# A change to a kernel

A Trainium2 kernel in raw Bass. Each change is traced through the code before it is run; then its result is given, and at the end why.

## The inputs

From the reference program:

~~~python
D_MODEL = 2048
BATCH = 1
SEQ = 128
DEPTH = 1
DEC_BATCH = 1
DEC_SEQ = 512
PAST_LEN = 128
GRID_W = 64
D_RNN = 1024
RNN_BLOCKS = 8
RNN_BS = D_RNN // RNN_BLOCKS
CONV_W = 4
CONV_LEFT = 2
LRU_C = 8.0
N_HEADS = 8
HD = 64
VD = 2 * HD
QK_W = N_HEADS * 2 * HD
ATT_W = N_HEADS * VD
Q_BLOCK = 128
ROPE_BASE = 10000.0
ROPE_AXIS_DIM = HD // 2
N_EXPERTS = 16
D_EXPERT = 1024
EC_FACTOR = 2
EPS = 1e-6
IN_COLS = 2 * D_RNN + 2 * QK_W + ATT_W + 2 * D_MODEL
SPLITS = (D_RNN, 2 * D_RNN, 2 * D_RNN + QK_W, 2 * D_RNN + 2 * QK_W, 2 * D_RNN + 2 * QK_W + ATT_W)
kernel_name = 'hybrid_diffusion_rglru_diffattn_ec'
~~~

The reference program's inputs, by name, type and shape:

~~~text
x_prompt: float32 [1, 128, 2048]
x_sample: float32 [1, 512, 2048]
cache_k: float32 [1, 1, 128, 8, 128]
cache_v: float32 [1, 1, 128, 8, 128]
state_rnn: float32 [1, 1, 2, 1024]
c: float32 [1, 2048]
c_ctx: float32 [2048]
w_mod: float32 [1, 2048, 12288]
b_mod: float32 [1, 12288]
g_pre1: float32 [1, 2048]
g_post1: float32 [1, 2048]
g_pre2: float32 [1, 2048]
g_post2: float32 [1, 2048]
w_in: float32 [1, 2048, 9216]
conv_w: float32 [1, 4, 1024]
conv_b: float32 [1, 1024]
lru_wr: float32 [1, 2, 8, 128, 128]
lru_br: float32 [1, 2, 1024]
lru_wi: float32 [1, 2, 8, 128, 128]
lru_bi: float32 [1, 2, 1024]
lru_lam: float32 [1, 2, 1024]
lam_q1: float32 [1, 64]
lam_k1: float32 [1, 64]
lam_q2: float32 [1, 64]
lam_k2: float32 [1, 64]
g_sub: float32 [1, 128]
w_a_out: float32 [1, 1024, 2048]
w_b_out: float32 [1, 1024, 2048]
w_o: float32 [1, 2048, 2048]
w_router: float32 [1, 2048, 16]
w_e_gate: float32 [1, 16, 2048, 1024]
w_e_up: float32 [1, 16, 2048, 1024]
w_e_down: float32 [1, 16, 1024, 2048]
~~~

## The kernel

This version passes the check below. Parts that the changes do not touch are left out, as marked.

~~~python
from contextlib import ExitStack
import numpy as np
import concourse.bass as bass
from concourse import mybir
F32 = mybir.dt.float32
F32R = mybir.dt.float32r
U32 = mybir.dt.uint32
ALU = mybir.AluOpType
ACT = mybir.ActivationFunctionType
AX = mybir.AxisListType
P = 128
D = 2048
N_LAT, N_CTX = 512, 128
N_TOK = N_LAT + N_CTX
TT = N_TOK // P
HALF = N_TOK // 2
KT = D // P
# ... lines 18 to 22 left out
NE = 16
D_EXP = 1024
CAP_LAT, CAP_CTX = 2 * N_LAT // NE, 2 * N_CTX // NE
CAP = CAP_LAT + CAP_CTX
# ... lines 27 to 35 left out
NSLOT = 8
# ... lines 37 to 63 left out
    def done(self, ins):
        ins.then_inc(self.sem, 1)
        self.n += 1
    def settle(self):
        self.eng.wait_ge(self.sem, self.n + self.off)
# ... lines 69 to 73 left out
def trunk(nc, a, out_ctx, out_lat, out_k, out_v, out_state):
    ctx = ExitStack()
    with ctx:
        base = -(-nc.sbuf_base // 64) * 64
        top = {"at": base}
        def at(name, shape, dt, offset):
            size = int(np.prod(shape[1:])) * 4
            assert offset % 32 == 0 and offset + size <= nc.sbuf_usable_end, (name, offset, size)
            return nc.alloc_sbuf_tensor_at(name, shape, dt, offset=offset)
# ... lines 83 to 96 left out
        ra, rb = area(KT * N_TOK * 4), area(KT * N_TOK * 4)
        hi = at("hi", [P, KT, N_TOK], F32R, ra)
        lo = at("lo", [P, KT, N_TOK], F32R, rb)
# ... lines 100 to 103 left out
        misc = at("misc", [P, 32], F32, area(128))
        stats = at("stats", [P, 64], F32, area(256))
        state_col = at("state_col", [P, 2 * NB], F32, area(64))
        eps_col, lam_col, gsub_col, ones_col = (misc[:, i:i + 1] for i in range(4))
# ... lines 108 to 118 left out
        zT = at("zT", [P, KT, N_TOK], F32, rb)
        x_in = at("x_in", [P, TT, D], F32, ra)
        xT = at("xT", [P, KT, N_TOK], F32, rb)
        A = place(s0, [("m_row0", [4, D], F32), ("m_row1", [4, D], F32), ("junk0", [P, D], F32),
# ... lines 123 to 141 left out
        C = place(s0, [("rope", [P, 2, N_LAT], F32), ("k_turn", [P, N_LAT], F32), ("q_turn", [P, N_LAT], F32),
# ... lines 143 to 157 left out
        lg = misc[:, 8:24]
        G = place(s0 + KT * N_TOK * 4, [("gate", [P, 2, 2, N_TOK], F32), ("mix_b", [P, N_TOK], F32)])
        t_out = at("t_out", [P, TT, D], F32, s0)
        late = s0 + TT * UB + 6016
        VL = at("vec_rows2", [P, 2, D], F32, late)
        NA, NB_ = 3 * P, 2 * P
        hiB = at("hiB", [P, KT, NB_], F32R, ra)
        hiA = at("hiA", [P, KT, NA], F32R, ra + KT * NB_ * 4)
        loA = at("loA", [P, KT, NA], F32R, rb)
        loB = at("loB", [P, KT, NB_], F32R, rb + KT * NA * 4)
# ... lines 168 to 173 stand in the diff
        rcols = at("rcols", [P, 64], F32, prm_at)
        rbias = at("rbias", [P, 2, NE], F32, prm_at + 256)
        T = place(s0 + TT * D * 4, [("aff", [P, 16], F32), ("affT", [NE, N_TOK], F32), ("vals", [NE, CAP], F32),
                                    ("idx", [NE, CAP], U32), ("idx_f", [NE, CAP], F32), ("wr", [P, KT, NE], F32),
                                    ("swr", [P, KT, NE], F32),
                                    ("sm", [P, 8], F32), ("sidx", [P, 1], U32),
                                    ("val_t", [P, NE], F32), ("idx_t", [P, NE], U32),
                                    ("val_e", [P, 1], F32), ("idx_e", [P, 1], U32)])
        vals_a = at("vals_a", [NE, CAP_LAT], F32, PLACED["wr"])
        idx_a = at("idx_a", [NE, CAP_LAT], U32, PLACED["wr"] + 256)
        idxf_a = at("idxf_a", [NE, CAP_LAT], F32, PLACED["wr"] + 512)
        pick = at("pick", [NE, CAP_LAT], F32, PLACED["wr"] + 768)
        rrows = at("rrows", [64, P], F32, PLACED["affT"])
        bias_in = at("bias_in", [P, 2, KT, NE], F32, s0 + 2048)
        bias_sum = at("bias_sum", [P, 2, NE], F32, s0 + 2048 + 2 * KT * NE * 4)
        assert ra == split_at + 2 * NHL * UB
# ... lines 190 to 197 left out
        raw2_at = rb + 2 * UB
        assert eb + 35840 <= raw2_at
        raw2 = at("raw2", [P, 3, D], F32, raw2_at)
        assert raw2_at + 3 * UB <= rb + KT * N_TOK * 4
        raw3 = at("raw3", [P, D], F32, late)
        Z = place(ra, [("f", [P, TT, D], F32)])
        junk2 = at("junk2", [P, D], F32, rb)
        G2 = at("G2", [P, 2, D], F32, raw_at)
        assert PLACED["idx_e"] + 64 <= late, PLACED["idx_e"] - s0 - TT * UB
        state_rows = at("state_rows", [2 * NB, P], F32, rb + UB)
        ps = ctx.enter_context(nc.psum_tensor("ps", [P, 8, 512], F32))
# ... lines 209 to 213 left out
        d_h2 = dram("d_h2", [N_TOK, D])
# ... lines 215 to 221 left out
        pool_own, dve_own, act_own = sem("pool_own"), sem("dve_own"), sem("act_own")
        par_loaded, x_loaded = sem("par_loaded"), [sem("x_loaded0"), sem("x_loaded1")]
        S = {n: sem(n) for n in (
# ... lines 225 to 239 left out
            "vrow_loaded", "vec_ready", "vec_stored", "vec_lat_loaded", "shift_loaded", "vec_ctx_loaded",
            "xt_loaded0", "xt_loaded1", "x2_ready", "x2_sqrt", "h2_ready",
            "h2_stored0", "h2_stored1", "x2T_done", "x2T_taken", "logit_done", "logit_max", "logit_exp",
            "aff_ready", "affT_done",
            "affT_taken", "top_ready", "topT_done", "wr_loaded",
            "idx_ready", "gathered", "xsT_done", "xs_hi_done", "xs_lo_done", "silu_done", "up_half", "hid_done", "hidT_done",
# ... lines 246 to 267 left out
        def split_hi(act, quad, j, fine=False):
# ... lines 269 to 271 left out
            for p in range(2 if fine else 1):
                act.wait_ge(halves_used, 2 * u + (p + 1 if fine else 2))
                s = half_of(p) if fine else slice(0, D)
                act.activation(w_hi[:, j % NHL, s], raw[:, j, s], ACT.Copy).then_inc(hi_ready, 1 if fine else 2)
# ... lines 276 to 290 left out
        def exp_split_hi(act, e, k):
            first = isinstance(e, int) and e == 0 and k < NEH
            act.wait_ge(raw_loaded[k % NSLOT], exp_loads(e, k))
            act.wait_ge(halves_used, used(Q_EXP * NRAW) if first else 2 * exp_unit(e, k))
            act.activation(we_hi[:, k % NEH, :], raw_slot(k), ACT.Copy).then_inc(hi_ready, 2)
# ... lines 296 to 304 left out
        def tile_hi(act, m):
            act.wait_ge(raw_loaded[m % NRAW], (m // NRAW + 1) * INC)
            for p in range(2):
                if 2 * m + p > 1:
                    act.wait_ge(halves_used, 2 * m + p - 1)
                act.activation(mod_w(m)[0][:, half_of(p)], raw[:, m % NRAW, half_of(p)], ACT.Copy).then_inc(hi_ready, 1)
# ... lines 311 to 341 left out
        def _(sp):
            def load(quad, j, parts):
                sp.wait_ge(lo_ready, 2 * (quad * NRAW + j + 1))
                for dst, src in parts:
                    sp.dma_start(dst, src).then_inc(raw_loaded[j], INC // 2)
# ... lines 347 to 361 left out
            with sp.Fori(0, 2) as c:
# ... lines 363 to 365 left out
            def mod_tiles(g, n):
                for k in range(MOD_FROM[n], MOD_FROM[n] + MOD_TILES[n]):
                    if k >= NMOD:
                        wait(sp, "mod_used", g * KT + k + 1 - NMOD)
                    else:
                        wait(sp, "mod_used", g * KT)
                        if g:
                            sp.wait_ge(S["mod_summed"], g)
                    sp.dma_start(mod_raw[:, k % NMOD, :], w_mod[k * P:(k + 1) * P, (g + 2) * D:(g + 3) * D]
# ... lines 375 to 381 left out
            with sp.Fori(1, 8) as i:
# ... lines 383 to 389 left out
            sp.wait_ge(halves_used, used(Q_AB * 4))
            sp.wait_ge(S["y_stored"], NB * 16)
            for i in range(2):
                ks = slice(4 * i, 4 * i + 4)
                sp.dma_start(zT[:, ks, :], zs[:, ks, :]).then_inc(S[f"z_loaded{i}"], 16)
            sp.wait_ge(S["z_loaded0"], 16)
            sp.wait_ge(S["o_stored"], (NH - 1) * 16)
            sp.dma_start(zT[:, NB:KT - 1, :], zs[:, NB:KT - 1, :]).then_inc(S["z_loaded0"], 16)
            sp.wait_ge(S["z_loaded1"], 16)
            sp.wait_ge(S["o_stored"], NH * 16)
            sp.dma_start(zT[:, KT - 1, :], zs[:, KT - 1, :]).then_inc(S["z_loaded1"], 16)
            with sp.Fori(1, 4) as i:
# ... lines 402 to 408 left out
            sp.wait_ge(phase, 4 * 4)
            for i, v in enumerate((2, 3)):
                sp.dma_start(VL[:, i, :], row(d_vec[v:v + 1, :])).then_inc(S["vec_lat_loaded"], 16)
            sp.dma_start(T["wr"][:], a["w_router"][0].rearrange("(k p) e -> p k e", p=P)
                         ).then_inc(S["wr_loaded"], 16)
            for v in range(2):
                sp.dma_start(rrows[16 * v:16 * v + 16, :], d_vec[v, :].rearrange("(r p) -> r p", p=P)
                             ).then_inc(S["wr_loaded"], 16)
                sp.dma_start(rrows[32 + 16 * v:48 + 16 * v, :], d_mod[v, 3 * D:4 * D].rearrange("(r p) -> r p", p=P)
# ... lines 418 to 425 left out
            def expert(e):
                for k in range(UNITS):
                    u, first = exp_unit(e, k), isinstance(e, int) and k < NSLOT
                    if not first:
                        sp.wait_ge(lo_ready, 2 * u - 6)
                    elif k < NRAW:
                        sp.wait_ge(lo_ready, 2 * u + 2)
                    elif k == 4:
                        sp.wait_ge(halves_used, used(Q_EXP * 4))
                    elif k == 6:
# ... lines 436 to 441 stand in the diff
                    else:
                        src = wd[bass.ds(e * D_EXP + (k - KT) * P, P), :]
                    sp.dma_start(raw_slot(k), src).then_inc(raw_loaded[k % NSLOT], 16)
            expert(0)
            with sp.Fori(1, NE) as e:
                expert(e)
            for v in range(2):
                sp.wait_ge(lo_ready, 2 * NRAW + 2 * (exp_unit(NE - 1, KT + v) + 1))
                sp.dma_start(G2[:, v, :], row(d_vec[4 + v:5 + v, :])).then_inc(S["g2_loaded"], 16)
        @block.gpsimd
        def _(pool):
# ... lines 453 to 473 left out
            for dst, src in loads:
                pool.dma_start(dst, src).then_inc(par_loaded, 16)
            pool.memset(A["zero"][:], 0.0).then_inc(pool_own, 1)
            pool.wait_ge(pool_own, 1)
# ... lines 478 to 501 left out
            def load_head(h):
# ... lines 503 to 507 left out
                for name, _, n, ready in turns:
                    pool.dma_start(C[name][:], d_proj[bass.ds((h + n) * P, P), :]).then_inc(S[ready], 16)
# ... lines 510 to 513 left out
                for _, turned, n, ready in turns:
                    for r in range(0, P, HD // 2):
                        pool.dma_start(C[turned][r:r + HD // 2, :],
                                       d_proj[bass.ds((h + n) * P + (r ^ (HD // 2)), HD // 2), 0:N_LAT]).then_inc(S[ready], 16)
# ... lines 518 to 555 left out
            for i, (g, gain) in enumerate(((4, "g_pre2"), (2, "g_post1"), (5, "g_post2"))):
                for v in range(2):
                    sl = slice(32 * i + 16 * v, 32 * i + 16 * v + 16)
# ... lines 559 to 575 left out
            change(pool, 4, False)
            def x_tile(q):
                t = ORDER[q]
                src = a["x_sample"][0][t * P:(t + 1) * P, :] if t < TT - 1 else a["x_prompt"][0]
                pool.dma_start(x_t[:, q % 2, :], src).then_inc(S[f"xt_loaded{q % 2}"], 16)
            def bcast(x):
                return x.to_broadcast([P, D])
            pool.wait_ge(halves_used, used((Q_O + 4) * 4))
            x_tile(0)
            pool.dma_start(shift[:], bcast(d_mod[1:2, 3 * D:4 * D])).then_inc(S["vec_ctx_loaded"], 16)
# ... lines 586 to 593 stand in the diff
                pool.wait_ge(S["h2_ready"], q + 1)
# ... lines 595 to 601 stand in the diff
                pool.wait_ge(S["idx_ready"], e + 1)
                plain()
                pool.indirect_dma_start(E["xs"][0:CAP, :], None, d_h2,
                                        bass.IndirectOffsetOnAxis(T["idx_e"][0:CAP, 0:1], 0)
                                        ).then_inc(S["gathered"], 16)
            def scatter(e):
                wait(pool, "ye_ready", 2 * e + 2)
                plain()
                pool.indirect_dma_start(d_f, bass.IndirectOffsetOnAxis(T["sidx"][0:CAP, 0:1], 0), E["ye"][0:CAP, :],
                                        None, compute_op=ALU.add).then_inc(S["scattered"], 16)
                stored("scattered", (e + 1) * 16, "ye_free")
            gather(0)
            with pool.Fori(0, NE - 1) as e:
                gather(e + 1)
                scatter(e)
            scatter(NE - 1)
            change(pool, 5, False)
        @block.scalar
        def _(act):
# ... lines 621 to 623 left out
            for dst, src in ((r1[0:16, :], a["c"][0]), (r1[16:32, :], a["c_ctx"])):
                act.dma_start(dst, src.rearrange("(r p) -> r p", p=P)).then_inc(S["c_loaded"], 16)
            act.dma_start(ident[:], a["ident"]).then_inc(S["c_loaded"], 16)
            act.wait_ge(S["const_set"], 1)
            act.activation(misc[:, 4:5], eps_col, ACT.Silu)
# ... lines 629 to 631 left out
            act.activation(c_hl[:, :, 0:2], A["sc"][:].rearrange("p (v k) -> p k v", v=2), ACT.Copy).then_inc(S["c_act"], 1)
            tile_hi(act, 0)
            def square(t):
                act.wait_ge(x_loaded[t % 2], (t // 2 + 1) * 16)
                own.settle()
                own.done(act.activation(A["junk0"][:], x_in[:, t, :], ACT.Square, accum_out=stats[:, t:t + 1]))
                own.settle()
                act.activation(stats[:, 8 + t:9 + t], stats[:, t:t + 1], ACT.Sqrt, bias=eps_col, scale=1.0 / D
                               ).then_inc(S["sqrt_x"], 1)
            def take_x(t):
                for kq in (0, 2):
                    act.wait_ge(S["x_turned"], 4 * t + kq + 1)
                    act.activation(xT[:, 4 * kq:4 * kq + 4, t * P:(t + 1) * P],
                                   ps[:, 4 + kq, :].rearrange("p (k n) -> p k n", k=4), ACT.Copy
                                   ).then_inc(S["xt_act"], 1)
            def tokens(k):
                for v, s in ((0, slice(0, N_LAT)), (1, slice(N_LAT, N_TOK))):
                    own.done(act.activation(xT[:, k, s], xT[:, k, s], ACT.Identity, scale=A["A1"][:, v, k:k + 1],
                                            bias=A["cols3"][:, 32 * v + k:32 * v + k + 1]))
                own.settle()
                act.activation(hi[:, k, :], xT[:, k, :], ACT.Copy).then_inc(S["tok_hi"], 1)
            def mod_half(g):
                act.wait_ge(halves_used, used((Q_MOD + g * 4 + 4) * 4))
                act.activation(A[f"m_row{g}"][:, 1024:2048].rearrange("p (b n) -> p b n", b=2), ps[0:4, 2:4, :], ACT.Copy
# ... lines 656 to 680 left out
            act.activation(A["lams"][0:1, 2:4], A["lams"][0:1, 0:2], ACT.Exp).then_inc(S["small_act"], 1)
            act.wait_ge(S["small_dve"], 2)
            act.activation(A["sp_b"][:], A["sp_a"][:], ACT.Exp, scale=-1.0).then_inc(S["small_act"], 1)
            for kq in range(4):
                split_hi(act, Q_V + 1, kq + 1)
            for u in range(32):
# ... lines 687 to 689 left out
                act.activation(stage[:, u % 2, 0:HALF], ps[:, 5, 0:HALF], ACT.Copy).then_inc(S["in_taken"], 1)
                act.wait_ge(halves_used, used(u + Q_IN * 4 + 1))
                act.activation(stage[:, u % 2, HALF:N_TOK], ps[:, 6, 0:HALF], ACT.Copy).then_inc(S["in_taken"], 1)
                if u % 8 == 6:
                    wait(act, "mod_used", (u // 8 + 1) * KT)
                    act.activation(acc_hi[:], mod_acc[:], ACT.Copy).then_inc(S["mod_hi"], 1)
            change(act, 2)
            att = C["att"]
            with act.Fori(0, NH) as h:
                def take(j, half):
# ... lines 700 to 704 left out
                    act.activation(C["g_stage"][:, j % 2, half * HALF:(half + 1) * HALF], ps[:, 5 + half, 0:HALF],
                                   ACT.Copy).then_inc(S["gate_taken"], 1)
                def lru_gates(d):
                    act.wait_ge(S["lru_mm"], h * 2 + d + 1)
                    for i, dst in ((0, "lr"), (1, "li")):
                        act.activation(halves(L[f"{dst}{d}"][:]), ps[:, 2 * i:2 * i + 2, 0:HALF], ACT.Sigmoid,
                                       bias=C["prm"][:, (BR, BI)[i] + d:(BR, BI)[i] + d + 1]).then_inc(S["lru_sig"], 1)
# ... lines 712 to 721 left out
                def exps(qt):
# ... lines 723 to 727 left out
                    for c in range(2):
                        if qt < TT - 1:
                            dst, src = halves(C["probs"][:, qt % 2, c, :]), ps[:, 2 * c:2 * c + 2, 0:HALF]
                        else:
                            dst, src = C["probs"][:, qt % 2, c, 0:P], ps[:, 2 * c, 0:P]
                        i = 4 * (qt % 2) + c
                        act.activation(dst, src, ACT.Exp, scale=ATT_SCALE, bias=att[:, i:i + 1],
                                       accum_out=att[:, 8 + i:9 + i]).then_inc(S["score_exp"], 1)
                def take_T(qt):
# ... lines 737 to 739 left out
                    if qt < TT - 1:
                        act.activation(C["pT"][:, 0:4, qt * P:(qt + 1) * P],
                                       ps[:, 4, :].rearrange("p (k n) -> p k n", k=4), ACT.Copy)
                        act.activation(C["pT"][:, 4, qt * P:(qt + 1) * P], ps[:, 7, 0:P], ACT.Copy
                                       ).then_inc(S["pdT_taken"], 1)
                    else:
                        act.activation(C["pT_ctx"][:], ps[:, 4, 0:P], ACT.Copy).then_inc(S["pdT_taken"], 1)
# ... lines 747 to 777 left out
                for b, s in ((0, slice(0, N_LAT)), (1, slice(N_LAT, N_TOK))):
# ... lines 779 to 782 left out
                for b, s in ((2, slice(0, N_LAT)), (3, slice(N_LAT, N_TOK))):
                    last = act.activation(rsd[:, s], ps[:, b, 0:s.stop - s.start], ACT.Sqrt, bias=eps_col)
                last.then_inc(S["ms_sqrt"], 1)
            def branch(k):
# ... lines 787 to 790 left out
                act.activation(hi[:, k, :], zT[:, k, :], ACT.Copy).then_inc(S["split_in_hi"], 1)
# ... lines 792 to 802 left out
            for x, cols in ((hiA, slice(NB_, N_TOK)), (hiB, slice(0, NB_))):
                for k in range(KT):
                    act.activation(x[:, k, :], mix[:, k, cols], ACT.Copy).then_inc(S["split_in_hi"], 1)
            def squares(ps_, c):
                b, n = o_banks(ps_, c)
                for i in range(n):
# ... lines 809 to 814 left out
                    act.activation((junk_a, junk_b)[ps_][:], ps[:, b + i, :], ACT.Square,
                                   accum_out=stats[:, 16 + 4 * t + c:17 + 4 * t + c]).then_inc(S["o_squared"], 1)
            def first_root(ps_):
                wait(act, "rs1_sum", ps_ + 1)
                sl = (slice(42, 45), slice(40, 42))[ps_]
                act.activation(stats[:, sl], stats[:, sl], ACT.Sqrt, bias=eps_col, scale=1.0 / D
                               ).then_inc(S["rs1_sqrt"], 1)
            def square(q):
                t = ORDER[q]
                act.wait_ge(S["x2_ready"], q + 1)
                if q >= 2:
                    act.wait_ge(S[f"h2_stored{q % 2}"], q // 2 * 16)
                own.done(act.activation(h2[:, q % 2, :], t_out[:, t, :], ACT.Square, accum_out=stats[:, 48 + t:49 + t]))
                own.settle()
# ... lines 829 to 843 stand in the diff
                act.activation(T["aff"][:], lg, ACT.Exp, bias=T["sm"][:, 1:2],
                               accum_out=T["sm"][:, 2:3]).then_inc(S["logit_exp"], 1)
            for c in range(4):
                for kq in range(4):
                    split_hi(act, Q_O + c, kq + 1)
                squares(0, c)
            first_root(0)
            for c in range(4):
                for kq in range(4):
                    if c < 3 or kq < 3:
                        split_hi(act, Q_O + 4 + c, kq + 1)
                    if c < 3:
# ... lines 856 to 858 left out
                            take_x2(c, (4, 5, 4, 5))
                        if kq == 3:
                            exp_logits(c)
                if c < 3:
                    act.wait_ge(S["logit_done"], c + 1)
                else:
                    act.activation(misc[:, 4:5], eps_col, ACT.Sqrt)
                squares(1, c)
            first_root(1)
            square(3)
# ... lines 869 to 876 stand in the diff
            def take_xs(e, par):
                b = 4 * par
                act.wait_ge(S["xsT_done"], 2 * e + 1)
                act.activation(xs_hi[:, 0:12, :].rearrange("p (b k) n -> p b (k n)", b=2), ps[:, b + 1:b + 3, 0:6 * CAP],
                               ACT.Copy).then_inc(S["xs_hi_done"], 1)
                act.wait_ge(S["xsT_done"], 2 * e + 2)
                act.activation(xs_hi[:, 12:16, :].rearrange("p k n -> p (k n)"), ps[:, b + 3, 0:4 * CAP],
                               ACT.Copy).then_inc(S["xs_hi_done"], 1)
            def expert(e, par, last):
                a_, b_ = 4 * par, 4 - 4 * par
                for k in range(NEH, UNITS + (0 if last else NEH)):
# ... lines 888 to 895 left out
                    if k == 17:
                        for h in range(2):
                            act.wait_ge(S["hidT_done"], 2 * e + h + 1)
                            act.activation(hid_hi[:, 4 * h:4 * h + 4, :].rearrange("p k n -> p (k n)"),
                                           ps[:, (a_, b_)[h], 0:4 * CAP], ACT.Copy).then_inc(S["hidT_hi"], 1)
# ... lines 901 to 904 left out
                act.activation(E["ye"][0:CAP, 0:1024].rearrange("p (b n) -> p b n", b=2), ps[0:CAP, a_:a_ + 2, :],
                               ACT.Identity, scale=T["val_e"][0:CAP, :]).then_inc(S["ye_ready"], 1)
            take_xs(0, 0)
            with act.Fori(0, NE // 2 - 1) as i:
                expert(2 * i, 0, False)
                expert(2 * i + 1, 1, False)
            expert(NE - 2, 0, False)
            expert(NE - 1, 1, True)
# ... lines 913 to 915 left out
            for t in range(TT):
# ... lines 917 to 919 left out
                own.done(act.activation(junk2[:], Z["f"][:, t, :], ACT.Square, accum_out=stats[:, t:t + 1]))
                own.settle()
                act.activation(stats[:, 8 + t:9 + t], stats[:, t:t + 1], ACT.Sqrt, bias=eps_col, scale=1.0 / D
                               ).then_inc(S["f_sqrt"], 1)
            for t in range(TT):
                wait(act, "y_done", t + 1)
                dst = out_lat[0, t * P:(t + 1) * P, :] if t < TT - 1 else out_ctx[0]
                act.dma_start(dst, Z["f"][:, t, :]).then_inc(S["y_out"], 16)
# ... lines 928 to 933 left out
        def _(dve):
# ... lines 935 to 937 left out
            TS, TTn, STT = dve.tensor_scalar, dve.tensor_tensor, dve.scalar_tensor_tensor
            dve.memset(eps_col, EPS)
# ... lines 940 to 952 left out
            def norm_diagonal(t):
                dve.wait_ge(S["sqrt_x"], t + 1)
                own.done(dve.reciprocal(stats[:, 16 + t:17 + t], stats[:, 8 + t:9 + t]))
                own.settle()
                TS(A["diag"][:, t % 2, :], ident[:], stats[:, 16 + t:17 + t], None, ALU.mult).then_inc(S["xn_ready"], 1)
# ... lines 958 to 962 left out
            def mod_columns(g, h):
# ... lines 964 to 966 left out
                dst = A["cols3"][:].rearrange("p (v n) -> p v n", v=2)[:, :, n:n + 8]
# ... lines 968 to 970 left out
                if g:
                    own.settle()
                    STT(A["A1"][:, :, 8 * h:8 * h + 8], dst, 1.0, A["cols_b"][:, None, 8 * h:8 * h + 8].to_broadcast([P, 2, 8]),
                        ALU.add, ALU.mult).then_inc(S["a1_ready"], 1)
# ... lines 975 to 1020 left out
            dve.tensor_reduce(A["lams"][0:1, 0:2], A["lamp"][:], AX.X, ALU.add).then_inc(S["small_dve"], 1)
# ... lines 1022 to 1024 left out
            TS(A["lams"][0:1, 5:6], A["lams"][0:1, 4:5], LAM_INIT, None, ALU.add).then_inc(S["lam_val"], 1)
# ... lines 1026 to 1086 left out
            def mod_row2(g):
                dve.wait_ge(S["b_loaded"], (g + 1) * 16)
                m = m_row2[:].rearrange("p (b n) -> p b n", b=4)
                TTn(m, ps[0:2, 0:4, :], m, ALU.add).then_inc(S["m_row_ready"], 1)
# ... lines 1091 to 1128 left out
            def head(h, final):
                split_lo(dve, Q_GATE + h, 1)
                dve.wait_ge(S["rope_loaded"], 16)
                def rotate(i, x, turned, loaded, dst):
# ... lines 1133 to 1135 left out
                    dve.tensor_copy(dst[:, N_LAT:], x[:, N_LAT:]).then_inc(S["qk_ready"], 1)
                    dve.wait_ge(S["rot_read"], h * 2 + i + 1)
                    own.settle()
                    TTn(dst[:, 0:N_LAT], x[:, 0:N_LAT], turned[:], ALU.add).then_inc(S["qk_ready"], 1)
# ... lines 1140 to 1145 left out
                def lru_square(d):
# ... lines 1147 to 1150 left out
                    STT(ld, ld, 1.0, lr, ALU.add, ALU.mult).then_inc(S["lru_q"], 1)
# ... lines 1152 to 1182 left out
                def row_max(qt):
# ... lines 1184 to 1189 left out
                    TS(att[:, i:i + 2], att[:, 16:18], -ATT_SCALE, None, ALU.mult).then_inc(S["score_max"], 1)
                def differ(qt):
# ... lines 1192 to 1201 left out
                    STT(p1, p1, att[:, 20:21], p2, ALU.mult, ALU.subtract).then_inc(S["pd_ready"], 1)
# ... lines 1203 to 1217 left out
                own.done(dve.reciprocal(rsd, rsd))
                own.settle()
                wait(dve, "o_n_free", h)
                for b, s in ((0, slice(0, N_LAT)), (1, slice(N_LAT, N_TOK))):
                    STT(C["o_n"][:, s], ps[:, b, 0:s.stop - s.start], gsub_col, rsd[:, s], ALU.mult, ALU.mult
# ... lines 1223 to 1229 left out
            own.done(TS(vec_rows[0:32, :], vec_rows[0:32, :], 1.0, None, ALU.add))
# ... lines 1231 to 1239 left out
            with dve.Fori(0, 4) as i:
                own.enter(i, 8)
                for j in range(4):
# ... lines 1243 to 1253 left out
                    TTn(m, m, G["mix_b"][:], ALU.add).then_inc(S["mix_done"], 1)
            own.leave(4)
            change(dve, 4)
            for n, (x, y, cols) in enumerate(((hiA, loA, slice(NB_, N_TOK)), (hiB, loB, slice(0, NB_)))):
# ... lines 1258 to 1260 left out
            def evict(ps_, c):
                b, n = o_banks(ps_, c)
                for i in range(n):
                    t = (2 + i, i)[ps_]
                    wait(dve, "o_squared", o_index(ps_, c, i))
                    cs = slice(c * 512, (c + 1) * 512)
                    TTn(t_out[:, t, cs], ps[:, b + i, :], VL[:, int(t == TT - 1), cs], ALU.mult).then_inc(S["o_taken"], 1)
            def by_channel(x):
                return x[:, :, None].to_broadcast([P, KT, NE])
            def router_weights():
# ... lines 1271 to 1273 left out
                for v in range(2):
                    own.done(TTn(bias_in[:, v, :, :], T["wr"][:], by_channel(rcols[:, 32 + 16 * v:48 + 16 * v]), ALU.mult))
                own.settle()
                for v in range(2):
                    last = dve.tensor_reduce(bias_sum[:, v, :], bias_in[:, v, :, :].rearrange("p k e -> p e k"), AX.X, ALU.add)
                    own.done(last) if v == 0 else last.then_inc(S["bias_in"], 1)
                own.done(TTn(T["swr"][:], T["wr"][:], by_channel(rcols[:, 0:16]), ALU.mult))
                own.settle()
                TTn(T["wr"][:], T["wr"][:], by_channel(rcols[:, 16:32]), ALU.mult).then_inc(S["swr_ready"], 1)
            def router_bias():
                wait(dve, "bias_out", 1)
                own.done(TS(rbias[:].rearrange("p v e -> p (v e)"), ps[:, 6, 64:64 + 2 * NE], float(P), None, ALU.mult))
            def first_norm(ps_):
                ts = ((2, 5), (0, 2))[ps_]
                sl = slice(40 + ts[0], 40 + ts[1])
                dve.tensor_reduce(stats[:, sl], stats[:, 16 + 4 * ts[0]:16 + 4 * ts[1]].rearrange("p (t c) -> p t c", c=4),
                                  AX.X, ALU.add).then_inc(S["rs1_sum"], 1)
                wait(dve, "rs1_sqrt", ps_ + 1)
                own.done(dve.reciprocal(stats[:, sl], stats[:, sl]))
            sm, aff = T["sm"], T["aff"]
            def residual(q):
                t = ORDER[q]
                x = t_out[:, t, :]
                dve.wait_ge(S[f"xt_loaded{q % 2}"], (q // 2 + 1) * 16)
# ... lines 1298 to 1310 stand in the diff
            def affinities(q):
                t = ORDER[q]
                dve.wait_ge(S["logit_done"], q + 1)
# ... lines 1314 to 1320 stand in the diff
                own.settle()
                TS(sm[:, 1:2], sm[:, 0:1], -1.0, None, ALU.mult).then_inc(S["logit_max"], 1)
                dve.wait_ge(S["logit_exp"], q + 1)
# ... lines 1324 to 1333 stand in the diff
                for r in rounds:
                    v8, i8 = vals[:, 8 * r:8 * r + 8], idx[:, 8 * r:8 * r + 8]
                    own.settle()
                    own.done(dve.max(v8, work))
                    own.settle()
                    own.done(dve.max_index(i8, v8, work))
                    own.settle()
                    if r != last:
                        own.done(dve.match_replace(work, v8, work, -1.0))
            def best_late(r):
                best(NB_, N_LAT, vals_a, idx_a, (r, r + 1), 7, 3)
            def best_context():
                best(N_LAT, N_TOK, T["vals"][:, CAP_LAT:], T["idx"][:, CAP_LAT:], range(2), 1, 3)
                own.done(dve.tensor_copy(idxf_a[:], idx_a[:]))
                own.done(dve.tensor_copy(T["idx_f"][:, CAP_LAT:], T["idx"][:, CAP_LAT:]))
                own.settle()
                own.done(TS(idxf_a[:], idxf_a[:], float(NB_), None, ALU.add))
                own.done(TS(T["idx_f"][:, CAP_LAT:], T["idx_f"][:, CAP_LAT:], float(N_LAT), None, ALU.add))
            def merge_best():
                v, f = T["vals"][:, 0:CAP_LAT], T["idx_f"][:, 0:CAP_LAT]
                own.settle()
                own.done(TTn(pick[:], v, vals_a[:, ::-1], ALU.is_ge))
                own.done(dve.tensor_copy(f, T["idx"][:, 0:CAP_LAT]))
# ... lines 1357 to 1362 left out
                TTn(f, f, idxf_a[:, ::-1], ALU.add).then_inc(S["top_ready"], 1)
# ... lines 1364 to 1374 left out
            for c in range(4):
                for kq in range(4):
                    if c < 3 or kq < 3:
                        split_lo(dve, Q_O + 4 + c, kq + 1)
                    if kq == 0 and c:
                        take_affinities(c - 1)
                    if c < 3:
                        if kq == 0:
                            residual(c)
                        if kq == 1:
                            second_scale(c)
                        if kq == 2:
                            second_shift(c)
                        if kq == 3:
# ... lines 1389 to 1409 stand in the diff
            own.done(dve.tensor_copy(T["val_t"][0:CAP, 0:NE], ps[0:CAP, 6, 0:NE]))
            own.done(dve.tensor_copy(T["idx_t"][0:CAP, 0:NE], ps[0:CAP, 7, 0:NE]))
            own.settle()
            dve.tensor_copy(T["idx_e"][0:CAP, :], T["idx_t"][0:CAP, 0:1]).then_inc(S["idx_ready"], 1)
            def take_xs(e, par):
                b = 4 * par
                dve.wait_ge(S["xs_hi_done"], 2 * e + 1)
                hi_, lo_ = (x[:, 0:12, :].rearrange("p (b k) n -> p b (k n)", b=2) for x in (xs_hi, xs_lo))
                TTn(lo_, ps[:, b + 1:b + 3, 0:6 * CAP], hi_.bitcast(F32), ALU.subtract).then_inc(S["xs_lo_done"], 1)
# ... lines 1419 to 1421 left out
            def expert(e, par, last):
                a_, b_ = 4 * par, 4 - 4 * par
                for k in range(NEH, UNITS + (0 if last else NEH)):
# ... lines 1425 to 1446 left out
                    if k == NEH and not last:
                        dve.tensor_copy(T["idx_e"][0:CAP, :], T["idx_t"][0:CAP, bass.ds(e + 1, 1)]
                                        ).then_inc(S["idx_ready"], 1)
                    if k == 12:
                        dve.tensor_copy(T["sidx"][0:CAP, :], T["idx_t"][0:CAP, bass.ds(e, 1)])
                        dve.tensor_copy(T["val_e"][0:CAP, :], T["val_t"][0:CAP, bass.ds(e, 1)]
# ... lines 1453 to 1457 left out
                TS(E["ye"][0:CAP, 1024:].rearrange("p (b n) -> p b n", b=2), ps[0:CAP, a_ + 2:a_ + 4, :],
                   T["val_e"][0:CAP, :], None, ALU.mult).then_inc(S["ye_ready"], 1)
# ... lines 1460 to 1462 left out
            with dve.Fori(0, NE // 2 - 1) as i:
                expert(2 * i, 0, False)
                expert(2 * i + 1, 1, False)
            expert(NE - 2, 0, False)
            expert(NE - 1, 1, True)
            change(dve, 5)
            dve.wait_ge(S["g2_loaded"], 32)
            for t in range(TT):
                wait(dve, "f_sqrt", t + 1)
                own.done(dve.reciprocal(stats[:, 16 + t:17 + t], stats[:, 8 + t:9 + t]))
                own.settle()
                f = Z["f"][:, t, :]
                own.done(STT(f, f, stats[:, 16 + t:17 + t], G2[:, int(t == TT - 1), :], ALU.mult, ALU.mult))
                own.settle()
                TTn(f, f, t_out[:, t, :], ALU.add).then_inc(S["y_done"], 1)
# ... lines 1478 to 1480 left out
        def _(pe):
            pe.sem_inc(halves_used, 2 * NHL)
            def turn(out, in_, n=P):
                return pe.transpose(out, in_, ident[0:n, 0:n])
            pe.wait_ge(S["c_loaded"], 48)
            turn(ps[:, 7, 0:32], A["rows1"][:], 32).then_inc(S["rows_turned"], 1)
# ... lines 1487 to 1518 left out
            def turn_parameters():
                pe.wait_ge(par_loaded, N_PAR * 16)
                turn(ps[:, 4, 0:48], A["rows3"][:], 48)
                turn(ps[:, 5, 0:105], A["rows2"][:], 105).then_inc(S["rows_turned"], 1)
# ... lines 1523 to 1590 left out
            def head(h, steps):
                def keys():
# ... lines 1593 to 1596 left out
                    turn(ps[:, 7, 0:P], C["k"][:, N_LAT:]).then_inc(S["kt_done"], 1)
# ... lines 1598 to 1673 left out
            with pe.Fori(0, 4) as i:
                for j in range(4):
                    unit_wait(pe, Q_AB + i, j)
                    wait(pe, "mix_done", i * 4 + j - 1)
                    for br in range(2):
                        for half in range(2):
                            ms = slice(half * HALF, (half + 1) * HALF)
                            out = ps[:, 4 * (j % 2) + 2 * br + half, 0:HALF]
                            for k in range(8 * br, 8 * br + 8):
                                if j == 0 and half == 0:
                                    pe.wait_ge(S["split_in_lo"], k + 1)
                                s = slice(k * P, (k + 1) * P)
# ... lines 1686 to 1692 left out
            def o_unit(ps_, c, kq):
# ... lines 1694 to 1696 left out
                for kk in range(4):
# ... lines 1698 to 1700 left out
                    s = slice(kk * 512, (kk + 1) * 512)
                    for i in range(n):
# ... lines 1703 to 1705 left out
                        ts = slice(i * P, (i + 1) * P)
# ... lines 1707 to 1711 left out
            def turn_x2(q, banks):
# ... lines 1713 to 1717 left out
                for g in range(4):
                    if g >= 2 and q < 3:
                        pe.wait_ge(S["x2T_taken"], 4 * q + g - 1)
                    elif g < 2 and 0 < q < 4:
                        pe.wait_ge(S["x2T_taken"], 4 * q - 1 + g)
                    elif g >= 2 and q == 4:
                        pe.wait_ge(S["x2T_taken"], 13 + g - 2)
                    for k in range(4 * g, 4 * g + 4):
                        last = turn(ps[:, banks[g], (k % 4) * P:(k % 4 + 1) * P],
                                    t_out[:, ORDER[q], k * P:(k + 1) * P])
                    last.then_inc(S["x2T_done"], 1)
            def router(q):
                if q == 0:
                    wait(pe, "swr_ready", 1)
# ... lines 1732 to 1745 stand in the diff
                    if c == 0 and kq == 3:
                        pe.wait_ge(S["wr_loaded"], 5 * 16)
                        turn(ps[:, 6, 0:64], rrows[:], 64).then_inc(S["rrows_turned"], 1)
                    if c == 2 and kq == 1:
                        wait(pe, "bias_in", 1)
                        pe.matmul(ps[:, 6, 64:64 + 2 * NE], mean_mat[:], bias_sum[:].rearrange("p v e -> p (v e)"),
                                  start=True, stop=True).then_inc(S["bias_out"], 1)
            for c in range(4):
                for kq in range(4):
                    o_unit(1, c, kq)
                    if c < 3:
                        if kq == 1:
                            turn_x2(c, (4, 5, 4, 5))
                        if kq == 2:
                            router(c)
                        if kq == 3:
# ... lines 1762 to 1771 stand in the diff
            def turn_xs(b, blocks, done):
                for k in blocks:
                    n = k % 6 if k < 12 else k - 12
                    xs = E["xs"][0:CAP, k // 2 * 2 * P + k % 2:(k // 2 + 1) * 2 * P:2]
                    last = turn(ps[:, b + 1 + k // 6, n * CAP:(n + 1) * CAP], xs, CAP)
                if done:
                    last.then_inc(S["xsT_done"], 1)
            def expert_half(e, k, p, out, b, s_hi, s_lo, start, stop, first_bank=None):
                pe.wait_ge(lo_ready, 2 * NRAW + 2 * exp_unit(e, k) + p + 1)
                for n in range(2):
                    s = slice(p * 1024 + n * 512, p * 1024 + (n + 1) * 512)
# ... lines 1783 to 1786 left out
            def expert(e, par, last_one):
# ... lines 1788 to 1796 left out
                if not last_one:
                    pe.wait_ge(S["gathered"], (e + 1) * 16 + 16)
                    turn_xs(b_, range(4), False)
                for h in range(2):
                    pe.wait_ge(S["hid_done"], 2 * e + h + 1)
                    for k in range(4):
                        last = turn(ps[:, (a_, b_)[h], k * CAP:(k + 1) * CAP],
# ... lines 1804 to 1813 left out
            pe.wait_ge(S["gathered"], 16)
            turn_xs(0, range(12), True)
            turn_xs(0, range(12, 16), True)
            with pe.Fori(0, NE // 2 - 1) as i:
                expert(2 * i, 0, False)
                expert(2 * i + 1, 1, False)
            expert(NE - 2, 0, False)
            expert(NE - 1, 1, True)
            change(pe, 5)
            turn(ps[0:16, 0, 0:P], state_col[:]).then_inc(S["state_turned"], 1)
# ... lines 1824 to 1843 left out
~~~

## The check

Each version is built for the chip and then run in the instruction-level simulator with its race detector on. The run must end, and the outputs must be finite and agree with the reference within bounds. A version can fail by a data race, a semaphore race, a deadlock, NaN or inf, wrong values, a read of memory that it has not written, or a refusal by the build. The simulator fills memory that was never written with NaN and refuses most reads of bytes that still belong to an earlier tile.

## Change 1, to the kernel above

~~~diff
--- before.py
+++ after.py
@@ -168,6 +168,10 @@
         x_t = at("x_t", [P, 2, D], F32, ra + KT * NB_ * 4)
         shift = at("shift", [P, D], F32, ra + KT * NB_ * 4 + 2 * UB)
         x2T = [at("x2T_a", [P, KT, P], F32, rb), at("x2T_b", [P, KT, P], F32, ra + KT * NB_ * 4 + UB)]
+        x2T_pair = at("x2T_pair", [P, KT, 2 * P], F32, ra)
+        logit_rows = at("logit_rows", [NE, 2 * P], F32, rb)
+        lg2 = at("lg2", [P, 2, NE], F32, rb + 1024)
+        aff2 = at("aff2", [P, 2, NE], F32, rb + 1024 + 128)
         h2 = at("h2", [P, 2, D], F32, rb + UB)
         junk_a = at("junk_a", [P, 512], F32, s0)
         junk_b = at("junk_b", [P, 512], F32, rb)
@@ -436,6 +440,8 @@
                         sp.wait_ge(S["o_taken"], 20)
                     elif k == 7:
                         sp.wait_ge(S["h2_stored1"], 2 * 16)
+                    if isinstance(e, int) and k == NSLOT:
+                        sp.wait_ge(S["gathered"], 16)
                     if k < KT:
                         src = (wg, wu)[k // 8][bass.ds(e * D + k % 8 * 2 * P, 2 * P), :].rearrange(
                             "(p j) f -> p (j f)", j=2)
@@ -586,8 +592,10 @@
             pool.wait_ge(S["o_taken"], 12)
             pool.dma_start(VL[:, 1, :], bcast(d_vec[1:2, :])).then_inc(S["vec_ctx_loaded"], 16)
             x_tile(1)
-            for q in range(TT):
+            def store_h2(q):
                 t = ORDER[q]
+                pool.dma_start(d_h2[t * P:(t + 1) * P, :], h2[:, q % 2, :]).then_inc(S[f"h2_stored{q % 2}"], 16)
+            for q in range(3):
                 pool.wait_ge(S["x2_ready"], q + 1)
                 if q + 2 < TT:
                     x_tile(q + 2)
@@ -595,7 +603,14 @@
                 if q == 0:
                     pool.dma_start(VL[:, 1, :], bcast(d_vec[0:1, :])).then_inc(S["shift_loaded"], 16)
                     pool.dma_start(shift[:], bcast(d_mod[0:1, 3 * D:4 * D])).then_inc(S["shift_loaded"], 16)
-                pool.dma_start(d_h2[t * P:(t + 1) * P, :], h2[:, q % 2, :]).then_inc(S[f"h2_stored{q % 2}"], 16)
+                store_h2(q)
+            pool.wait_ge(S["shift_loaded"], 32)
+            pool.wait_ge(S["h2_ready"], 4)
+            pool.tensor_tensor(h2[:, 0, :], h2[:, 0, :], shift[:], ALU.add).then_inc(pool_own, 1)
+            pool.wait_ge(S["h2_ready"], 5)
+            store_h2(3)
+            pool.wait_ge(pool_own, 2)
+            store_h2(4)
             pool.wait_ge(S["h2_stored0"], 3 * 16)
             pool.wait_ge(S["h2_stored1"], 2 * 16)
             def gather(e):
@@ -829,15 +844,16 @@
                 act.activation(stats[:, 48 + t:49 + t], stats[:, 48 + t:49 + t], ACT.Sqrt, bias=eps_col, scale=1.0 / D
                                ).then_inc(S["x2_sqrt"], 1)
             def take_x2(q, banks):
-                dst = x2T[q // 4]
                 for g in range(4):
+                    ks = slice(4 * g, 4 * g + 4)
+                    dst = x2T[0][:, ks, :] if q < 3 else x2T_pair[:, ks, (q - 3) * P:(q - 2) * P]
                     act.wait_ge(S["x2T_done"], 4 * q + g + 1)
                     if g == 0:
-                        if 0 < q < 4:
+                        if 0 < q < 3:
                             act.wait_ge(S["logit_done"], q)
                         if q == 3:
                             wait(act, "o_squared", 20)
-                    act.activation(dst[:, 4 * g:4 * g + 4, :].rearrange("p k n -> p (k n)"), ps[:, banks[g], :], ACT.Copy
+                    act.activation(dst, ps[:, banks[g], :].rearrange("p (k n) -> p k n", k=4), ACT.Copy
                                    ).then_inc(S["x2T_taken"], 1)
             def exp_logits(q):
                 act.wait_ge(S["logit_max"], q + 1)
@@ -869,8 +885,13 @@
             take_x2(3, (4, 5, 0, 1))
             square(4)
             take_x2(4, (2, 3, 4, 5))
-            exp_logits(3)
-            exp_logits(4)
+            act.activation(misc[:, 4:5], eps_col, ACT.Exp)
+            act.wait_ge(S["logit_done"], 4)
+            act.activation(logit_rows[:], ps[0:NE, 6, 0:2 * P], ACT.Copy).then_inc(S["x2T_taken"], 1)
+            act.wait_ge(S["logit_max"], 4)
+            for i in range(2):
+                act.activation(aff2[:, i, :], lg2[:, i, :], ACT.Exp, bias=T["sm"][:, 2 + i:3 + i],
+                               accum_out=T["sm"][:, 4 + i:5 + i]).then_inc(S["logit_exp"], 1)
             act.activation(misc[:, 4:5], eps_col, ACT.Silu)
             for k in range(NEH):
                 exp_split_hi(act, 0, k)
@@ -1298,13 +1319,17 @@
                 dve.wait_ge(S["o_taken"], 12 if q < 3 else 20)
                 own.settle()
                 STT(x, x, stats[:, 40 + t:41 + t], x_t[:, q % 2, :], ALU.mult, ALU.add).then_inc(S["x2_ready"], 1)
-            def second_scale(q):
+            def second_scale(q, ready=False):
                 t = ORDER[q]
                 dve.wait_ge(S["x2_sqrt"], q + 1)
                 own.done(dve.reciprocal(stats[:, 56 + t:57 + t], stats[:, 48 + t:49 + t]))
                 own.settle()
                 dve.wait_ge(*((S["vec_ctx_loaded"], 32) if q == 0 else (S["shift_loaded"], 32)))
-                own.done(STT(h2[:, q % 2, :], t_out[:, t, :], stats[:, 56 + t:57 + t], VL[:, 1, :], ALU.mult, ALU.mult))
+                last = STT(h2[:, q % 2, :], t_out[:, t, :], stats[:, 56 + t:57 + t], VL[:, 1, :], ALU.mult, ALU.mult)
+                if ready:
+                    last.then_inc(S["h2_ready"], 1)
+                else:
+                    own.done(last)
             def second_shift(q):
                 own.settle()
                 TTn(h2[:, q % 2, :], h2[:, q % 2, :], shift[:], ALU.add).then_inc(S["h2_ready"], 1)
@@ -1314,7 +1339,7 @@
                 if q:
                     dve.wait_ge(S["affT_done"], q)
                 own.settle()
-                own.done(STT(lg, ps[:, 6 + q // 4, 0:NE], stats[:, 56 + t:57 + t], rbias[:, int(t == TT - 1), :],
+                own.done(STT(lg, ps[:, 6, 0:NE], stats[:, 56 + t:57 + t], rbias[:, int(t == TT - 1), :],
                              ALU.mult, ALU.add))
                 own.settle()
                 own.done(dve.tensor_reduce(sm[:, 0:1], lg, AX.X, ALU.max))
@@ -1324,10 +1349,27 @@
                 own.done(dve.reciprocal(sm[:, 3:4], sm[:, 2:3]))
                 own.settle()
                 TS(aff[:], aff[:], sm[:, 3:4], None, ALU.mult).then_inc(S["aff_ready"], 1)
+            def last_affinities():
+                dve.wait_ge(S["logit_done"], 5)
+                for i in range(2):
+                    own.done(STT(lg2[:, i, :], ps[:, 7, NE * i:NE * i + NE], stats[:, 56 + i:57 + i], rbias[:, 0, :],
+                                 ALU.mult, ALU.add))
+                own.settle()
+                own.done(dve.tensor_reduce(sm[:, 0:2], lg2[:], AX.X, ALU.max))
+                own.settle()
+                TS(sm[:, 2:4], sm[:, 0:2], -1.0, None, ALU.mult).then_inc(S["logit_max"], 1)
+                dve.wait_ge(S["logit_exp"], 5)
+                own.done(dve.reciprocal(sm[:, 6:8], sm[:, 4:6]))
+                own.settle()
+                for i in range(2):
+                    last = TS(aff2[:, i, :], aff2[:, i, :], sm[:, 6 + i:7 + i], None, ALU.mult)
+                    own.done(last) if i == 0 else last.then_inc(S["aff_ready"], 1)
+                dve.wait_ge(S["affT_done"], 4)
+                dve.tensor_copy(T["affT"][:, 0:2 * P], ps[0:NE, 0, 0:2 * P]).then_inc(S["affT_taken"], 1)
             def take_affinities(q):
                 t = ORDER[q]
                 dve.wait_ge(S["affT_done"], q + 1)
-                dve.tensor_copy(T["affT"][:, t * P:(t + 1) * P], ps[0:NE, 7 if q < 3 else 0, 0:P]).then_inc(S["affT_taken"], 1)
+                dve.tensor_copy(T["affT"][:, t * P:(t + 1) * P], ps[0:NE, 7, 0:P]).then_inc(S["affT_taken"], 1)
             def best(b, e, vals, idx, rounds, last, tiles):
                 dve.wait_ge(S["affT_taken"], tiles)
                 work = T["affT"][:, b:e]
@@ -1389,21 +1431,16 @@
                             affinities(c)
                     else:
                         best_late(2 * kq)
-                        if kq == 3:
-                            best_context()
                 evict(1, c)
             first_norm(1)
             residual(3)
             residual(4)
             second_scale(3)
+            second_scale(4, True)
             second_shift(3)
-            second_scale(4)
-            second_shift(4)
-            affinities(3)
-            take_affinities(3)
-            affinities(4)
-            take_affinities(4)
-            best(0, NB_, T["vals"], T["idx"], range(8), 7, TT)
+            best_context()
+            last_affinities()
+            best(0, NB_, T["vals"], T["idx"], range(8), 7, 4)
             merge_best()
             own.settle()
             dve.wait_ge(S["topT_done"], 1)
@@ -1732,14 +1769,30 @@
                 for k in range(KT):
                     if k % 4 == 0:
                         pe.wait_ge(S["x2T_taken"], 4 * q + k // 4 + 1)
-                    last = pe.matmul(ps[:, 6 + q // 4, 0:NE], x2T[q // 4][:, k, :],
+                    last = pe.matmul(ps[:, 6, 0:NE], x2T[0][:, k, :],
                                      (T["swr"], T["wr"])[int(q == 0)][:, k, :], start=(k == 0), stop=(k == KT - 1))
                 last.then_inc(S["logit_done"], 1)
             def turn_affinities(q):
                 pe.wait_ge(S["aff_ready"], q + 1)
                 if q:
                     pe.wait_ge(S["affT_taken"], q)
-                turn(ps[0:NE, 7 if q < 3 else 0, 0:P], T["aff"][:]).then_inc(S["affT_done"], 1)
+                turn(ps[0:NE, 7, 0:P], T["aff"][:]).then_inc(S["affT_done"], 1)
+            def router_pair():
+                for k in range(KT):
+                    if k % 4 == 0:
+                        pe.wait_ge(S["x2T_taken"], 17 + k // 4)
+                    last = pe.matmul(ps[0:NE, 6, 0:2 * P], T["swr"][:, k, :], x2T_pair[:, k, :], start=(k == 0), stop=(k == KT - 1))
+                last.then_inc(S["logit_done"], 1)
+                pe.wait_ge(S["affT_taken"], 3)
+                pe.wait_ge(S["x2T_taken"], 21)
+                for i in range(2):
+                    last = turn(ps[:, 7, NE * i:NE * i + NE], logit_rows[:, i * P:(i + 1) * P], NE)
+                last.then_inc(S["logit_done"], 1)
+            def turn_last_affinities():
+                pe.wait_ge(S["aff_ready"], 4)
+                for i in range(2):
+                    last = turn(ps[0:NE, 0, i * P:(i + 1) * P], aff2[:, i, :])
+                last.then_inc(S["affT_done"], 1)
             for c in range(4):
                 for kq in range(4):
                     o_unit(0, c, kq)
@@ -1762,10 +1815,8 @@
                             turn_affinities(c)
             turn_x2(3, (4, 5, 0, 1))
             turn_x2(4, (2, 3, 4, 5))
-            router(3)
-            router(4)
-            turn_affinities(3)
-            turn_affinities(4)
+            router_pair()
+            turn_last_affinities()
             pe.wait_ge(S["top_ready"], 1)
             turn(ps[0:CAP, 6, 0:NE], T["vals"][:], NE)
             turn(ps[0:CAP, 7, 0:NE], T["idx_f"][:], NE).then_inc(S["topT_done"], 1)
~~~

### Trace

1. Hunks in order.
- Allocation: `x2T_pair` [P,16,256] at ra; `logit_rows` at rb; `lg2` at rb+1024; `aff2` at rb+1152.
- SP: expert(0), k == 8 also waits `gathered` 16.
- Pool: q loop cut to 3; an added Pool `tensor_tensor` on h2 slot 0, `pool_own` 2; stores 3 and 4 by hand.
- ACT `take_x2`: tiles 3 and 4 go to the pair buffer; `logit_done` wait now only for q 1, 2.
- ACT tail: `logit_rows` copy (x2T_taken 21), two Exp (logit_exp 4, 5).
- DVE: `second_scale(4, True)` increments `h2_ready`; `affinities` and `take_affinities` lose their bank choice; new `last_affinities`; `best_context` moved; `best(0, NB_)` waits 4 instead of TT.
- PE: `router_pair` (bank 6), row turns (bank 7), `turn_last_affinities` (bank 0).

2. Bytes of `x2T_pair`. 16·256·4 = 16384, so ra..ra+16384, exactly `hiB` [P,16,256]. `x_t` starts at ra+16384 and does not overlap. Could PE still be reading `hiB` in `o_unit(1, c, kq)`? At q == 3, g == 0, ACT executes `wait(act, "o_squared", 20)`; those squares read the finished O banks, so the matmuls are over. DVE's read of `hiB` for `loB` precedes those matmuls. The assertion `ra == split_at + 2 * NHL * UB` suggests that `we_hi` may reach into ra (its placement is left out). If so, ACT's `exp_split_hi(act, 0, k)` comes after `act.wait_ge(S["logit_max"], 4)`, which DVE gives after `logit_done` 5, which PE gives after the pair matmuls. Nothing overwrites the pair early.

3. Bytes at rb. `logit_rows` covers 1024 bytes, `lg2` and `aff2` 128 each, ending at rb+1280. They sit on `x2T_a` (8192) and `junk_b` (2048); `h2` begins at rb+8192. Is x2T_a still being read? Its last reader is `router(2)`; ACT writes `logit_rows` after `logit_done` 4, which the later `router_pair` gives. `junk_b` is last written in `squares(1, 3)`, whose increments are in the `o_squared` 20 that ACT itself waited for. DVE writes `lg2` after `logit_done` 5, behind `x2T_taken` 21. Later overlays (E, through the gather) come after `idx_ready`, behind all of this.

4. x2T_taken counts. Five `take_x2` calls give 20; `logit_rows` gives 21. `router_pair` waits 17, 18, 19, 20 at k = 0, 4, 8, 12. At 17 all of tile 3 (16) and group 0 of tile 4 are in; at 20 everything is. The destination [P,4,128] matches the source viewed `(k n) -> k n`. `turn_x2(4)` waits 13 and 14 for banks 4 and 5, unchanged and right.

5. Matmul operands. Stationary `T["swr"][:, k, :]` is [128,16], moving [128,256], output ps[0:16, 6, 0:256], 1 KiB in one bank. The TensorE page of the Trainium skill allows a 512-column moving operand. The result is logits[e, n], the transpose of the old layout. `swr` is right for latent tiles, as `int(q == 0)` picks `wr` only for q = 0. `start=(k == 0)` clears bank 6's bits; is another group open there? The bias matmul was consumed in pass 0, and DVE's read in `affinities(2)` precedes `aff_ready` 3, which PE awaits in `turn_affinities(2)`. No collision.

6. Row turns. PE waits `affT_taken` 3, so DVE's copy out of bank 7 by `take_affinities(2)`, issued at c = 3, kq = 0, is over, and `x2T_taken` 21 means the rows are written. The input is [16,128] with a 16×16 identity, the output ps[:, 7, 16i:16i+16]. Two turns in one bank overwrite disjoint columns and accumulate nothing. `logit_done` becomes 5 with the second; matmuls complete in program order by the TensorE page.

7. logit chain numbers. logit_done: 3 routers, 4, 5. logit_max: 3, then 4; ACT waits 4. logit_exp: 3, then 4 and 5; DVE waits 5. aff_ready: 3, then 4; PE waits 4. affT_done: 3, then 4; DVE waits 4. affT_taken: 3, then 4; `best(0, NB_, ..., 7, 4)` waits 4. No printed wait asks for an old fifth value.

8. `sm` reuse, 8 columns: max 0:2, negated 2:4, sums 4:6, reciprocals 6:8. Does writing 0:4 hit a reader? ACT's bias read of column 1 ended with logit_exp 3. DVE's read of column 3 in the aff scaling ended with `aff_ready` 3, and DVE waited `affT_done` 3 afterwards. The reduce of `lg2` [P,2,16] over X gives [P,2]. The settle between each pair is written. Before `logit_max` 4 both `lg2` writes were settled, so ACT's reads are covered.

9. Does `aff_ready` 4 cover both scalings? The i = 0 result has only `own`; the i = 1 instruction carries the increment. DVE's queue is strict FIFO, and the VectorE page says the next op starts after the pipe drains; by the time the later op completes, the earlier has landed. The same reasoning covers ordered `h2_ready` counts.

10. Bank 0. `turn_last_affinities` writes ps[0:16, 0, 0:256]; the previous reader, `take_x2(3)` group 2, ended at x2T_taken 15, and PE has waited 21. DVE copies to `affT[:, 0:256]` after affT_done 4. Tile i is used as token tile i, with `stats[:, 56 + i]`; this needs ORDER[3], ORDER[4] = 0, 1. ORDER is left out; `first_norm(1)` on stats of tiles 0 and 1 fits it.

11. h2 path. h2_ready reaches 3 after q = 2. DVE: `second_scale(3)` writes slot 1; `second_scale(4, True)` writes slot 0, count 4; `second_shift(3)`, count 5. Does the slot-0 write overtake the store of q = 2? It waits x2_sqrt 5, and `square(4)` waits `h2_stored0` 32, which is q = 0 and 2. Pool waits 4, adds `shift`, waits 5, stores slot 1, waits `pool_own` 2, stores slot 0. Stores total 48 and 32, matching the waits. `shift` is loaded (`shift_loaded` 32) and afterwards only read. GpSimd on SBUF fp32 is legal. The memset gave `pool_own` 1; other increments on left-out lines cannot be seen. If there were one, the wait for 2 would pass early.

12. Pool loop: q = 0, 1, 2 issue x_tile 2, 3, 4, so all five load. The dropped x2_ready 4, 5 waits guarded no load.

13. Cycles. DVE's earlier wait for x2_sqrt 5 needs ACT's `take_x2(3)`, needing PE's `turn_x2(3)`, needing residual(3), already issued. ACT's wait for `h2_stored0` 32 needs only h2_ready 3. SP's wait on `gathered` at k = 8 needs `idx_ready` 1, before which no slot past 7 is required. A later gather needs expert work that needs the first, so 16 means gather(0).

14. `best_context` moved: it waits affT_taken 3, reads `idx_a` finished in `best_late(6)`, and precedes `merge_best`, which consumes `idxf_a`. Unaffected.

15. Weighing: the counts and overlays traced close, apart from left-out points such as the placement of `we_hi`, ORDER and `pool_own`. The riskiest new access is the `x2T_pair` write over `hiB`, closed by `wait(act, "o_squared", 20)`. The forecast is a pass.

Verdict before the run: it passes the check (chance of passing: 83 in 100).

### Result

The version passed the check. It also gave the right result on a Trainium2 chip.

## Why change 1 passed

A near version failed with a data race:

~~~text
RaceCondition: Single-core race (core 0)
READ(h2_146) without proper synchronization with prior op WRITE(h2_146) which is DVE instruction #1192, but this READ is only synchronized with DVE instructions through #1191. The current op is SDMA packets on SWDGE queue 0 (qPoolDynamic) engines 0,1,2,3,4,5,6,7,8,9,10,11,12,13,14,15 (#312 on engine 0).
Prior Instruction I-5660 : DVE TensorTensor wait:S[dve_own]>=536 out=[dt.float32@h2_146_set+2048:[[4096, 128], [1, 2048]]] in=[dt.float32@h2_146_set+2048:[[4096, 128], [1, 2048]], dt.float32@shift_139_set:[[2048, 128], [1, 2048]]] op=AluOpType.add  update:S[h2_ready]++1
[cut]
~~~

From that version to this one:

~~~diff
--- before.py
+++ after.py
@@ -593,6 +593,8 @@
             pool.dma_start(VL[:, 1, :], bcast(d_vec[1:2, :])).then_inc(S["vec_ctx_loaded"], 16)
             x_tile(1)
-            for q in range(TT):
+            def store_h2(q):
                 t = ORDER[q]
+                pool.dma_start(d_h2[t * P:(t + 1) * P, :], h2[:, q % 2, :]).then_inc(S[f"h2_stored{q % 2}"], 16)
+            for q in range(3):
                 pool.wait_ge(S["x2_ready"], q + 1)
                 if q + 2 < TT:
@@ -602,9 +604,12 @@
                     pool.dma_start(VL[:, 1, :], bcast(d_vec[0:1, :])).then_inc(S["shift_loaded"], 16)
                     pool.dma_start(shift[:], bcast(d_mod[0:1, 3 * D:4 * D])).then_inc(S["shift_loaded"], 16)
-                if q == 4:
-                    pool.wait_ge(S["shift_loaded"], 32)
-                    pool.tensor_tensor(h2[:, 0, :], h2[:, 0, :], shift[:], ALU.add).then_inc(pool_own, 1)
-                    pool.wait_ge(pool_own, 2)
-                pool.dma_start(d_h2[t * P:(t + 1) * P, :], h2[:, q % 2, :]).then_inc(S[f"h2_stored{q % 2}"], 16)
+                store_h2(q)
+            pool.wait_ge(S["shift_loaded"], 32)
+            pool.wait_ge(S["h2_ready"], 4)
+            pool.tensor_tensor(h2[:, 0, :], h2[:, 0, :], shift[:], ALU.add).then_inc(pool_own, 1)
+            pool.wait_ge(S["h2_ready"], 5)
+            store_h2(3)
+            pool.wait_ge(pool_own, 2)
+            store_h2(4)
             pool.wait_ge(S["h2_stored0"], 3 * 16)
             pool.wait_ge(S["h2_stored1"], 2 * 16)
~~~

`h2_ready` no longer counts tiles in order. DVE issues `second_scale(3)`, `second_scale(4, True)` and `second_shift(3)`; the middle one makes the count 4 and only the last makes it 5. So 4 means slot 0 is scaled for q = 4, while slot 1 may still lack its shift.

This version puts `pool.wait_ge(S["h2_ready"], 5)` before `store_h2(3)`, which reads slot 1. The Pool add on slot 0 needs only 4, and `pool.wait_ge(pool_own, 2)` covers `store_h2(4)`.

The near version kept `for q in range(TT)`, whose wait is `q + 1`: at q = 3 it waited for 4 and then issued the store. The message names that pair. The prior write I-5660 is the DVE add of `shift` into h2 at +2048 (slot 1), #1192, which updates `h2_ready`; the SWDGE read was synchronized only through #1191, the scale that gave 4.

The rule comes from the code and the message: a wait covers DVE's instructions only through the last increment it counts, in DVE's issue order. The DMA page adds that any semaphore wait happens on the issuing sequencer, before dispatch, so nothing later would hold that store.

The trace in hindsight. Step 11 decided it: "count 4; `second_shift(3)`, count 5", then "waits 5, stores slot 1". Recounted, it holds.

Step 9 overreaches: "the next op starts after the pipe drains; by the time the later op completes, the earlier has landed." The VectorE page calls that drain "not a data-visibility fence" and says an op that is not held starts earlier. The message's "through #1191" shows that the checker counts DVE progress as a prefix.

Left-out lines: step 2 guessed where `we_hi` lies, step 5 when `router_bias` runs, step 10 `ORDER`, step 11 other `pool_own` increments. The pass settles these for the checker, and the right chip result agrees.

To carry over. When a change reorders or adds increments of a shared ready counter, list which instruction produces each value and check every `q + 1` style wait against that list and the slot it is meant to guard.
